# A change to a kernel

A Trainium2 kernel in Tile for eight cores. Each change is traced through the code before it is run; then its result is given, and at the end why.

## The inputs

From the reference program:

~~~python
D_MODEL = 1024
BATCH = 1
SEQ = 512
DEPTH = 2
DEC_BATCH = 1
DEC_SEQ = 256
PAST_LEN = 128
A_GROUPS = ((128, 1), (512, 4), (2048, 16))
A_HEADS = 8
A_HEAD_DIM = 64
A_WIDTH = A_HEADS * A_HEAD_DIM
A_QKV_W = len(A_GROUPS) * A_WIDTH
B_HEADS = 4
B_DK = 128
B_DV = 256
B_KW = B_HEADS * B_DK
B_VW = B_HEADS * B_DV
B_GATE_RANK = 16
B_GATE_TAU = 16.0
B_CHUNK = 64
D_FF = 4 * D_MODEL
EPS = 1e-6
NEG = -1e30
IN_SPLITS = [A_QKV_W, A_QKV_W, A_QKV_W,
             B_KW, B_KW, B_VW, B_VW,
             B_GATE_RANK, B_GATE_RANK,
             D_MODEL, D_MODEL]
IN_COLS = int(sum(IN_SPLITS))
IN_SPLIT_POINTS = [int(c) for c in np.cumsum(IN_SPLITS)[:-1]]
kernel_name = "hybrid_dilated_gla_encoder"
_drawn_inputs = setup_float32
def setup_float32(seed: int = 0) -> dict:
    key = jax.random.key(0)
    ks = jax.random.split(key, 16)
    f32 = jnp.float32
    def nrm(k, shape, scale):
        return jax.random.normal(k, shape, f32) * scale
    return {
        "x_prompt": nrm(ks[0], (BATCH, SEQ, D_MODEL), 1.0),
        "x_sample": nrm(ks[1], (DEC_BATCH, DEC_SEQ, D_MODEL), 1.0),
        "norm_mix_g": 1.0 + nrm(ks[2], (DEPTH, D_MODEL), 0.02),
        "w_in": nrm(ks[3], (DEPTH, D_MODEL, IN_COLS), D_MODEL ** -0.5),
        "gla_w_gate_fwd": nrm(ks[4], (DEPTH, B_GATE_RANK, B_KW), B_GATE_RANK ** -0.5),
        "gla_b_gate_fwd": nrm(ks[5], (DEPTH, B_KW), 0.1),
        "gla_w_gate_bwd": nrm(ks[6], (DEPTH, B_GATE_RANK, B_KW), B_GATE_RANK ** -0.5),
        "gla_b_gate_bwd": nrm(ks[7], (DEPTH, B_KW), 0.1),
        "gla_norm_g": 1.0 + nrm(ks[8], (DEPTH, B_DV), 0.02),
        "w_branch_a": nrm(ks[9], (DEPTH, A_WIDTH, D_MODEL), A_WIDTH ** -0.5),
        "w_branch_b": nrm(ks[10], (DEPTH, B_VW, D_MODEL), B_VW ** -0.5),
        "w_out": nrm(ks[11], (DEPTH, D_MODEL, D_MODEL), D_MODEL ** -0.5),
        "norm_ffn_g": 1.0 + nrm(ks[12], (DEPTH, D_MODEL), 0.02),
        "w_ff1": nrm(ks[13], (DEPTH, D_MODEL, D_FF), D_MODEL ** -0.5),
        "w_ff2": nrm(ks[14], (DEPTH, D_FF, D_MODEL), D_FF ** -0.5),
        "final_norm_g": 1.0 + nrm(ks[15], (D_MODEL,), 0.02),
    }
def setup_float32(seed=0):
    import zlib
    import numpy as np
    out = dict(_drawn_inputs(seed))
    spreads = {}
    factors = {'norm_mix_g': 2.862,
     'gla_b_gate_fwd': 3.953,
     'gla_b_gate_bwd': 4.224,
     'gla_norm_g': 6.832,
     'final_norm_g': 8.11,
     'norm_ffn_g': 8.0}
    for name, (base, spread) in spreads.items():
        noise = np.random.default_rng([zlib.crc32(name.encode()), seed]).standard_normal(out[name].shape)
        drawn = base * np.exp(spread * noise) if base else spread * noise
        out[name] = __import__('jax').numpy.asarray(drawn.astype(out[name].dtype))
    for name, factor in factors.items():
        out[name] = (out[name] * factor).astype(out[name].dtype)
    return out
def setup_inputs():
    return {k: jnp.asarray(v).astype(jnp.bfloat16) for k, v in setup_float32(0).items()}
~~~

## The kernel

This version passes the check below. Parts that the changes do not touch are left out, as marked.

~~~python
import concourse.bass as bass
import concourse.tile as tile
from concourse import mybir
BF = mybir.dt.bfloat16
F32 = mybir.dt.float32
I32 = mybir.dt.int32
U16 = mybir.dt.uint16
ALU = mybir.AluOpType
ACT = mybir.ActivationFunctionType
AX = mybir.AxisListType
GROUPS = [list(range(8))]
D = 1024
# ... lines 13 to 31 left out
    pass
class Event:
    def __init__(self):
        self.t = None
class Req:
    def __init__(self, eng, *need, gap=0.0):
        self.eng, self.need, self.gap = eng, need, gap
def pe(cost, *need):
    return Req((("PE", cost),), *need)
def dv(n, *need, k=1, half=False):
    return Req((("V", k * (0.067 + n / (1920.0 if half else 960.0))),), *need)
def ac(n, *need, k=1):
# ... lines 44 to 49 stand in the diff
    return Req(((None, 0.0),), *need, gap=t)
class Weave:
    SEM = 0.2
    def __init__(self):
        self.seqs = []
        self.free_at = dict.fromkeys(("PE", "V", "S", "G", None), 0.0)
        self.avail = {}
        self.refs = {}
        self.start = self.end = 0.0
        self.got, self.eng = [], None
        self.credit = 0.0
        self.load_next = None
        self.kids = {}
    def add(self, gen, prio, name="", at=None):
        q = Stream()
        q.gen, q.prio, q.name, q.k = gen, prio, name, 0
        q.ready, q.last, q.req = (self.end, self.eng, None) if at is None else (at, None, None)
# ... lines 67 to 78 left out
    def when(self, q):
        r = q.req
        lag = LAG.get((q.name, q.k), 0.0)
        tags, t0 = [], q.ready + r.gap + lag
        for alts in r.need:
# ... lines 84 to 90 left out
            t0 = max(t0, best[0])
            tags.append(best[1])
        best = None
        for eng, cost in r.eng:
# ... lines 95 to 99 left out
    def run(self):
        while self.seqs:
# ... lines 102 to 122 left out
                    w, q = w2, q2
            t, eng, cost, tags = w
            self.start, self.end, self.got, self.eng = t, t + cost, tags, eng
            for tag in tags:
                self.avail[tag] = None
            if eng:
                if eng == "PE":
                    self.credit = min(self.credit + self.end - self.free_at[eng], 1.0)
                    while self.credit > 0.0:
                        used = self.load_next()
                        if not used:
                            break
                        self.credit -= used / 0.85
                self.free_at[eng] = self.end
            q.ready, q.last = self.end, eng
            q.k += 1
            self.step(q)
def kernel(tc, ins, outs):
    nc = tc.nc
    V, S, G, PE, SY = nc.vector, nc.scalar, nc.gpsimd, nc.tensor, nc.sync
    with (
        tc.sbuf_pool(name="const", bufs=1) as cp,
# ... lines 145 to 148 left out
    ):
        S.preload_act_table_set("natural_log_exp_and_others")
        TG = 256
        deferred, hold = [], [None]
        MM = ("mm0", "mm1")
        def cd_ps(shape, dt=F32):
            return pp.tile(shape, dt, name="cd", tag="cd")
        streams, groups = [], []
        for nm, key, T in (("P", "x_prompt", 512), ("S", "x_sample", 256)):
# ... lines 158 to 168 left out
        for g in groups:
            g.xn = ap.tile([128, 2, D], BF, name=f"xn{g.nm}", tag=f"xf{g.nm}")
# ... lines 171 to 199 left out
        S.dma_start(out=vec[0:8, :], in_=ins["norm_mix_g"][0].rearrange("(r p) -> r p", p=128))
        S.dma_start(out=vec[8:9, :], in_=ins["norm_mix_g"][1:2, bass.ds(pid_s * 128, 128)])
        S.dma_start(out=vec[9:11, :], in_=ins["norm_ffn_g"][:, :])
        S.dma_start(out=vec[11:12, :], in_=ins["final_norm_g"][:].rearrange("(r p) -> r p", p=128))
        S.dma_start(out=vec[16:18, :], in_=ins["gla_norm_g"][:, :])
        def load_in_weights(l):
# ... lines 206 to 213 left out
            if l == 0:
                load_x(groups[1])
            load(out=wT[:, :, 384:512], in_=w[:, :, bass.ds(4608 + half_pid * 128, 128)])
            load(out=wT[:, :, 512:640], in_=w[:, :, bass.ds(5120 + half_pid * 128, 128)])
            if l == 0:
                load_x(groups[2])
            for j, base in ((5, 6656), (6, 7712), (7, 8736)):
# ... lines 221 to 227 stand in the diff
            wg = wp.tile([128, 2, 128], BF, name="wg", tag=f"wg{l}")
            V.memset(wg[:], 0.0)
            load(out=wg[0:16, 0, :], in_=ins["gla_w_gate_fwd"][l])
# ... lines 231 to 234 left out
        def load_mid(l):
# ... lines 236 to 244 left out
        def load_ffn(l):
# ... lines 246 to 261 left out
        load_ffn(0)
        identf = cp.tile([128, 128], F32, name="identf")
        G.memset(identf[:], 1.0)
        G.affine_select(out=identf[:], in_=identf[:], pattern=[[-1, 128]], compare_op=ALU.is_equal, fill=0.0, base=0, channel_multiplier=1)
        ident = cp.tile([128, 128], BF, name="ident")
        V.tensor_copy(ident[:], identf[:])
        onesb = cp.tile([128, 128], BF, name="onesb")
        V.memset(onesb[:], 1.0)
        onesf = cp.tile([128, 128], F32, name="onesf")
# ... lines 271 to 276 stand in the diff
        V.tensor_copy(gm0[:], vps[:, 0:8])
        for g in groups:
            g.xg = ap.tile([128, 8, TG], BF, name=f"xg{g.nm}")
            g.ssg = ap.tile([8, TG], BF, name=f"ssg{g.nm}")
            g.xres = ap.tile([128, TG], F32, name=f"xres{g.nm}")
            g.rs_b = ap.tile([128, TG], F32, name=f"rsb{g.nm}")
            g.rs_c = ap.tile([128, 4], F32, name=f"rsc{g.nm}")
        def ps_tile(shape, dt=F32, i=0):
            tag = weave.got[i]
            return pp.tile(shape, dt, name="ps", tag=tag), tag
        def evict_copy(out, in_):
            if weave.eng == "V":
# ... lines 289 to 294 stand in the diff
        EV = 10.5
        def par(view, j):
            return view.rearrange("p (i c) -> p c i", c=2)[:, j, :]
        def norm_scales(g, k, rows=True, cols=True, rows_pow=-0.5):
            ss = g.ssg
            yield pe(0.13 * rows + 0.1 * cols, ("cd",))
# ... lines 301 to 309 left out
            if cols:
                yield ac(4, k=2)
                S.activation(g.rs_c[:], pc, ACT.Ln, scale=1.0 / D, bias=eps_c[:])
                S.activation(g.rs_c[:], g.rs_c[:], ACT.Exp, scale=-0.5)
            if rows:
                yield ac(TG)
                S.activation(g.rs_b[:], ps[:, 0:TG], ACT.Ln, scale=1.0 / D, bias=eps_c[:])
                weave.free(tag)
                yield ac(TG)
                S.activation(g.rs_b[:], g.rs_b[:], ACT.Exp, scale=rows_pow)
            else:
                weave.free(tag)
        def first_transposes(g):
            for q in range(2):
                yield pe(0.85, MM)
                pt, tag = ps_tile([128, 4, TG], BF)
                for b in range(2):
                    for i in range(4):
                        PE.transpose(pt[:, i, b * 128:(b + 1) * 128], g.xn[:, b, (4 * q + i) * 128:(4 * q + i + 1) * 128], ident[:])
# ... lines 329 to 337 stand in the diff
        def norm(g, l):
            yield E(f"x{l}", g.nm)
            if l == 0:
                ss = rp.tile([128, 2], F32, name="ss0", tag=f"ss0{g.nm}", bufs=1)
                junk = rp.tile([128, D], BF, name="junk", tag="F1S0", bufs=1)
                for b in range(2):
                    yield ac(D)
                    S.activation(junk[:], g.xn[:, b, :], ACT.Square, accum_out=ss[:, b:b + 1])
                yield dv(128, k=2)
                dg = rp.tile([128, 2, 128], BF, name="dg", tag=f"dg{g.nm}", bufs=1)
                for b in range(2):
                    V.tensor_scalar(dg[:, b, :], ident[:], ss[:, b:b + 1], None, ALU.mult)
                yield pe(0.2, ("cd",))
                ps, tag = ps_tile([128, TG])
                for b in range(2):
                    PE.matmul(ps[:, b * 128:(b + 1) * 128], lhsT=onesb[:], rhs=dg[:, b, :], start=True, stop=True)
                yield dv(TG)
                V.tensor_copy(g.ssg[0:1, :], ps[0:1, :])
# ... lines 356 to 378 stand in the diff
            G.iota(i128[:], pattern=[[-1, 128]], base=128, channel_multiplier=1)
            near = rp.tile([128, 3, 128], F32, name="near", tag="pr0", bufs=1)
            wide = [rp.tile([128, 2, 384], F32, name="wide", tag=f"sb{h}", bufs=1) for h in range(2)]
            dist = [near[:, i, :] for i in range(3)] + [wide[h][:, j, :] for h in range(2) for j in range(2)]
# ... lines 383 to 396 stand in the diff
            mpen = rp.tile([128, 2, 128], F32, name="mpen", tag="ptS0", bufs=1)
            mi = rp.tile([128, 2, 128], I32, name="mi", tag="ptS1", bufs=1)
            for gi, m in ((0, 1), (1, 7)):
                yield dv(128, k=2)
                V.tensor_scalar(mi[:, gi, :], i128[:], m, None, ALU.bitwise_and)
                V.tensor_scalar(mpen[:, gi, :], mi[:, gi, :], 0.5, -1e30, ALU.is_gt, ALU.mult)
            pen = rp.tile([128, 384], F32, name="pen", tag="pr1", bufs=1)
            for i, dh in enumerate((0, 1, -1)):
                yield ac(128)
                S.activation(dist[i], dist[i], ACT.Abs)
                for gi in (1, 2):
# ... lines 408 to 414 left out
                    for st in streams:
                        n0 = 2 if st.ng == 1 else 3
                        for h in range(st.ng):
                            hh = h - dh
                            if not 0 <= hh < st.ng:
                                continue
                            for j in range(2):
# ... lines 422 to 427 left out
                                else:
                                    G.tensor_copy(dst, first)
            for h in range(2):
                for j in range(2):
                    d_ = dist[3 + 2 * h + j]
                    yield ac(384)
                    S.activation(d_, d_, ACT.Abs)
                    yield dv(384)
                    V.tensor_scalar(pen[:], d_, 64.5, -1e30, ALU.is_gt, ALU.mult)
                    yield dv(384)
# ... lines 438 to 458 stand in the diff
            st.kB = rp.tile([128, T], BF, name="kB", tag=f"kB{nm}", bufs=1)
            st.gr = rp.tile([128, 3, T], BF, name="gr", tag=f"gr{nm}", bufs=1)
        def banks(g, l):
            if g.nm != "S0" and (l == 0 or E("att0", "S").t is not None):
                return MM + ("O", "S")
            return MM
        def tiles_T(g, l, js, evict):
# ... lines 466 to 475 left out
        def rs_wide(g, p0, p1, n):
            return g.rs_b[p0:p1, :].unsqueeze(1).to_broadcast([p1 - p0, n, TG])
# ... lines 478 to 511 left out
        def evict_vC(g, l, ps, tag):
            st = g.st
            yield E(f"n{l}", g.nm)
            for j in range(2):
                yield ac(128)
                S.activation(st.vC[:, 2 * g.h + j, :, 64:128], ps[:, j, :].rearrange("p (g e) -> p g e", g=2), ACT.Copy, scale=g.rs_c[:, 2 + j:3 + j])
            weave.free(tag)
            done_a(st, l)
# ... lines 520 to 529 stand in the diff
            if tally(f"a{l}", st.nm, 3 * st.ng):
                mark(f"a{l}", st.nm)
                child(open_mix(st, l), 0.5, f"open{l}{st.nm}")
        def project(g, l):
            st, wN = g.st, WT[l].get("wN")
            yield E(f"x{l}", g.nm)
            yield E(f"in{l}")
# ... lines 537 to 569 left out
        def gates_ab(st, l):
            T = st.T
            yield E(f"wr{l}", st.nm)
            for k in (2, 1):
# ... lines 574 to 586 stand in the diff
        def gates_r(st, l):
            yield E("vc")
            st.sg = rp.tile([128, 3, st.T], BF, name="sg", tag=f"sg{st.nm}", bufs=1)
# ... lines 590 to 602 stand in the diff
            st.wr = rp.tile([128, T], BF, name="wr", tag=f"wr{st.nm}", bufs=1)
            V.scalar_tensor_tensor(st.wr[:], st.gr[:, 0, :], vc[:, 16 + l:17 + l], st.sg[:, 0, :], ALU.mult, ALU.mult)
            mark(f"wr{l}", st.nm)
        def attention(st, l):
            yield E("tables")
            yield E(f"a{l}", st.nm)
            yield pause(0.0, ("O",))
            st.O = pp.tile([128, st.ng, 2, 128], F32, name="O", tag="O")
# ... lines 611 to 614 left out
        def att_block(st, g, l, j):
            h = g.h
            k0, n0 = (0, 2) if st.ng == 1 else (h, 3)
            O = st.O[:, h]
            keys = [(0, None, k0 * 128, n0 * 128)]
            for gi in (1, 2):
                for hh in range(st.ng):
                    keys.append((gi, hh, None, 128))
            Wd = (n0 + 2 * st.ng) * 128
            yield pe(Wd / 1950.0 + 0.1, ("S",))
# ... lines 625 to 632 stand in the diff
            sb = rp.tile([128, Wd], F32, name="sb", tag=btag, bufs=1)
            m = rp.tile([128, 1], F32, name="m", tag="m" + btag, bufs=1)
            V.tensor_tensor_reduce(sb[:], sp[:, 0:Wd], st.bias[:, 2 * h + j, :], 0.125, -3e38, ALU.add, ALU.max, m[:])
            V.tensor_scalar(m[:], m[:], -1.0, None, ALU.mult)
            weave.free(stag)
            yield ac(Wd + 130, ("pr0", "pr1"))
            rtag = weave.got[0]
            pr = rp.tile([128, Wd], BF, name="pr", tag=rtag, bufs=1)
            S.activation(pr[:], sb[:], ACT.Exp, bias=m[:])
            weave.free(btag)
            yield pe(0.065 * Wd / 128, ("pt",))
            pt, ttag = ps_tile([128, Wd], BF)
            for c in range(Wd // 128):
                PE.transpose(pt[:, c * 128:(c + 1) * 128], pr[:, c * 128:(c + 1) * 128], ident[:])
# ... lines 647 to 658 left out
            if tally(f"att{l}", g.nm, 2):
                yield ac(TG)
                rl = rp.tile([128, 2, 128], F32, name="rl", tag=f"rl{g.nm}", bufs=1)
# ... lines 662 to 674 left out
                wait(st.cc, 2 + 4 * h, [g.oa[:]])
# ... lines 676 to 683 left out
        def open_mix(st, l):
# ... lines 685 to 687 left out
            for g in st.groups:
                g.og = ap.tile([128, 8, TG], BF, name="og", tag=f"oh{g.nm}")
                g.oa = ap.tile([128, 8, 128], BF, name="oa", tag=f"oa{g.nm}")
                g.mg = ap.tile([128, 8, TG], BF, name="mg", tag=f"xf{g.nm}")
# ... lines 692 to 706 left out
        def gla(st, l):
            T, nb, nm = st.T, st.nb, st.nm
# ... lines 709 to 723 left out
            cs = st.cs
            mid = cs[:, :, 64:T:128]
            sta = cs[:, :, 0:T:128]
            end = cs[:, :, 128:T + 1:128]
            ex, U = [None, None], [None, None]
            qe = rp.tile([128, 2, T], BF, name="qe", tag=f"qe{nm}", bufs=1)
            ke = rp.tile([128, 2, T], BF, name="ke", tag=f"ke{nm}", bufs=1)
            sa = rp.tile([128, 2, nb, 128], BF, name="sa", tag=f"sa{nm}", bufs=1)
            ed = rp.tile([128, 3, 2, nb], F32, name="ed", tag=f"ed{nm}", bufs=1)
            def decay(d):
                yield pe(T / 1950.0, ("g", "pt"))
                z, tag = ps_tile([128, T])
                PE.matmul(z[:], lhsT=wg[:, d, :], rhs=lrT[:], start=True, stop=True)
# ... lines 737 to 766 stand in the diff
                kp, tag = ps_tile([128, nb, 128], BF)
                for n in range(nb):
                    PE.transpose(kp[:, n, :], ke[:, d, n * 128:(n + 1) * 128], ident[:])
                yield either(T, half=True)
                kn = rp.tile([128, nb, 128], BF, name="kn", tag=f"kn{nm}{d}", bufs=1)
                evict_copy(kn[:], kp[:])
                weave.free(tag)
                yield ev("ed")
# ... lines 775 to 788 left out
                for k in range(1, nb):
                    n = k if d == 0 else nb - 1 - k
                    cur = U[d][:, n - 1 if d == 0 else n + 1, :]
                    if k != nb - 1:
                        yield dv(128)
                        V.scalar_tensor_tensor(U[d][:, n, :], cur, ed[:, 2, d, n:n + 1], U[d][:, n, :], ALU.mult, ALU.add)
                    child(state(d, n, cur), p, f"sa{l}{nm}")
            def edges():
                yield dv(4, k=3)
                V.tensor_tensor(ed[:, 0], mid, sta, ALU.subtract)
# ... lines 799 to 812 stand in the diff
            def state(d, n, cur):
                yield Req((("V", 0.2), ("S", 0.29)))
                if weave.eng == "V":
                    V.tensor_scalar(sa[:, d, n, :], cur, ed[:, d, d, n:n + 1], None, ALU.mult)
                else:
                    S.activation(sa[:, d, n, :], cur, ACT.Copy, scale=ed[:, d, d, n:n + 1])
                if tally(f"sa{l}", nm, 2 * (nb - 1)):
# ... lines 820 to 822 left out
            yield ev("ke")
            yield ev("qe")
            yield pe(0.134 * nb, ("S",))
            at, tag = ps_tile([128, 2, nb, 128])
            for d in range(2):
                for n in range(nb):
# ... lines 829 to 837 stand in the diff
            o, otag = ps_tile([128, T])
            for n in range(nb):
                c0, c1 = n * 128, (n + 1) * 128
                ms = [(st.nat[:, n, 128:256], ats[:, n, :])]
                if n > 0:
                    ms.append((sa[:, 0, n, :], qe[:, 0, c0:c1]))
                if n < nb - 1:
                    ms.append((sa[:, 1, n, :], qe[:, 1, c0:c1]))
# ... lines 846 to 856 left out
            row = rp.tile([1, T], BF, name="row", tag=f"kn{nm}0", bufs=1)
# ... lines 858 to 868 left out
            st.rB = rp.tile([128, T], F32, name="rB", tag=f"F2{nm}1", bufs=1)
# ... lines 870 to 875 left out
            for g in st.groups:
                child(share_b(g, l), p, f"pb{l}{g.nm}")
        def values(st, l, o, otag):
            yield E(f"wr{l}", st.nm)
            yield dv(st.T)
            st.t1 = rp.tile([128, st.T], F32, name="t1", tag=f"F2{st.nm}0", bufs=1)
            V.tensor_tensor(st.t1[:], o[:], st.wr[:], ALU.mult)
            weave.free(otag, 2)
            mark(f"t1{l}", st.nm)
# ... lines 885 to 893 stand in the diff
            mark(f"og{l}", g.nm, LAT["og"])
        def merge(g, l):
            st = g.st
            pr = 3 + 10 * (g.nm == "S0")
            yield E(f"og{l}", g.nm)
            yield E(f"mid{l}")
# ... lines 900 to 904 left out
            tb = rp.tile([128, TG], F32, name="tb", tag=f"tb{g.nm}", bufs=1)
# ... lines 906 to 915 left out
            for r in range(8):
                for k in range(2):
                    p0 = 64 * k
                    PE.matmul(ya[k][0][:], lhsT=wa[p0:p0 + 64, r, :], rhs=g.oa[p0:p0 + 64, r, :], start=(r == 0), stop=(r == 7))
            yield E(f"gab{l}", st.nm)
            ta = rp.tile([128, TG], F32, name="ta", tag=f"ta{g.nm}", bufs=1)
            for k in range(2):
                yield dv(128)
# ... lines 924 to 932 stand in the diff
            yield pause(LAT["mg"])
            yield pe(1.05, ("cd",))
            ps, tag = ps_tile([128, TG])
            for r in range(8):
                PE.matmul(ps[:], lhsT=wo[:, r, :], rhs=g.mg[:, r, :], start=(r == 0), stop=(r == 7))
            yield E("res", g.nm)
            yield dv(TG)
            V.tensor_tensor(g.xres[:], g.xres[:], ps[:], ALU.add)
# ... lines 941 to 944 left out
        def spread_x(g, gain, prio, key):
            cc, i = g.cc_x, g.slot_x
            def sent():
                if tally(key, g.nm, 2):
                    wait(cc, i, [g.xg[:], g.ssg[:]])
# ... lines 950 to 973 left out
        def ffn(g, l):
# ... lines 975 to 977 left out
            hid = ap.tile([128, 4, TG], BF, name="hid", tag=f"oh{g.nm}")
            fp = ap.tile([128, 8, TG], BF, name="fp", tag=f"xf{g.nm}")
            def act(ps, tag, f):
                yield either(2 * TG, ("rel0", "rel1"))
                rtag = weave.got[0]
                rl = rp.tile([128, 2, TG], BF, name="rel", tag=rtag, bufs=1)
                if weave.eng == "V":
                    V.tensor_scalar(rl[:], ps[:], 0.0, None, ALU.max)
# ... lines 986 to 993 stand in the diff
            def out(ps, tag, d):
                yield either(2 * TG)
                evict_copy(fp[:, d:d + 2, :], ps[:])
                weave.free(tag)
                if tally(f"fp{l}", g.nm, 4):
                    child(ffn_end(g, l, fp), 5 + (g.nm == "S0"), f"end{l}{g.nm}")
# ... lines 1000 to 1015 left out
            yield E(f"hid{l}", g.nm)
            for d in range(0, 8, 2):
                yield pe(1.05, MM)
                ps, tag = ps_tile([128, 2, TG])
                for k in range(2):
                    for f in range(4):
                        PE.matmul(ps[:, k, :], lhsT=w2[:, f, (d + k) * 128:(d + k + 1) * 128], rhs=hid[:, f, :], start=(f == 0), stop=(f == 3))
                child(out(ps, tag, d), EV, f"out{l}{g.nm}")
            drop(l, "ffn")
        def ffn_end(g, l, fp):
            yield E(f"rs{l}", g.nm)
            yield pl()
            g.fs = rp.tile([128, TG], BF, name="fs", tag=f"fs{g.nm}", bufs=1)
            with tc.collective(replica_groups=GROUPS, shared_outs=[g.fs[:], g.xg[:], g.ssg[:]], shared_ins=[fp[:]], sems=2, stream=f"{g.nm}B") as cc:
                i1 = cc.remote_dma_broadcast_einops(g.fs[:], fp[:].rearrange("p r t -> p (r t)"), remote_sem=cc.sems[0],
# ... lines 1031 to 1042 stand in the diff
        def finish(g):
            yield E("x2", g.nm)
            yield from norm_scales(g, 8, rows=False)
            out = outs[0 if g.st.nm == "P" else 1]
            def half(pt, tag, ot, b, eng):
                if eng == "V":
                    yield dv(560)
                    V.tensor_scalar(ot[:, 0:560], pt[:, 0:560], g.rs_c[:, b:b + 1], None, ALU.mult)
# ... lines 1051 to 1054 left out
                if tally(f"ot{b}", g.nm, 2):
                    SY.dma_start(out=out[0, g.t0 + b * 128:g.t0 + (b + 1) * 128, :], in_=ot[:])
            for b in range(2):
                yield pe(0.5, MM)
                pt, tag = ps_tile([128, D], BF)
                for r in range(8):
                    PE.transpose(pt[:, r * 128:(r + 1) * 128], g.xg[:, r, b * 128:(b + 1) * 128], ident[:])
                ot = rp.tile([128, D], BF, name="ot", tag=dict(P0="sb", P1="ptS", S0="pr")[g.nm] + str(b), bufs=1)
                for eng in "VS":
# ... lines 1064 to 1070 stand in the diff
        def E(*key):
            return events.setdefault(key, Event())
        def mark(*key):
            key, t = (key[:-1], key[-1]) if isinstance(key[-1], float) else (key, 0.0)
            E(*key).t = weave.end + Weave.SEM + t
        def tally(what, nm, n):
            left[what, nm] = left.get((what, nm), 0) + 1
            return left[what, nm] == n
        def drop(l, what):
            left[l, what] = left.get((l, what), 0) + 1
            try_loads()
        def hook(what, g):
            hooks.add((what, g.nm))
            try_loads()
        def try_loads():
            for what, when, run in (("in", ("ffn0", "P0"), load_in1), ("mid", ("ffn0", "P0"), load_mid), ("ffn", ("ffn0", "P0"), load_ffn)):
                if left.get((0, what)) == 3 and when in hooks and what not in loaded:
                    loaded.add(what)
                    hold[0] = deferred
                    run(1)
                    hold[0] = None
                    deferred.append(lambda what=what: mark(f"{what}1", 3.0))
        def load_in1(l):
            WT[1]["wT"], WT[1]["wN"] = load_in_weights(1)
            WT[1]["wg"] = load_gates(1)
        hooks, loaded = set(), set()
        vc = cp.tile([128, 32], F32, name="vc")
        def residuals():
            yield E("n0", "P1")
            yield pe(0.05, ("cd",))
            ps, tag = ps_tile([128, 32])
            PE.matmul(ps[:], lhsT=vec[:], rhs=ident[0:32, 0:32], start=True, stop=True)
# ... lines 1103 to 1105 left out
            mark("vc")
            yield E("b0", "P")
            for g in groups:
                yield pause(6.0)
                yield pe(0.15, ("cd",))
                pt, tag = ps_tile([128, TG], BF)
                for b in range(2):
                    PE.transpose(pt[:, b * 128:(b + 1) * 128], g.xo[:, b, :], ident[:])
                yield ac(TG)
                S.copy(g.xres[:], pt[:])
                weave.free(tag)
# ... lines 1117 to 1123 stand in the diff
                late = st.nm == "S"
                weave.add(gla(st, l), 1 + 10 * late, name=f"gla{l}{st.nm}", at=0.0)
                weave.add(attention(st, l), 2 + 10 * late, name=f"attn{l}{st.nm}", at=0.0)
            for g in groups:
                weave.add(merge(g, l), 3 + 10 * (g.nm == "S0"), name=f"mrg{l}{g.nm}", at=0.0)
                weave.add(norm(g, l), 0, name=f"nrm{l}{g.nm}", at=0.0)
                weave.add(project(g, l), 21 + 10 * (g.nm == "S0"), name=f"prj{l}{g.nm}", at=0.0)
        weave.add(residuals(), 0, name="res", at=0.0)
        weave.add(tables(), 25, name="tables", at=0.0)
        with tc.manual_schedule(engines={mybir.EngineType.PE, mybir.EngineType.Pool, mybir.EngineType.DVE, mybir.EngineType.Activation}):
            weave.run()
~~~

## The check

Each version is built for the chip and then run in the instruction-level simulator with its race detector on. The run must end, and the outputs must be finite and agree with the reference within bounds. A version can fail by a data race, a semaphore race, a deadlock, NaN or inf, wrong values, a read of memory that it has not written, or a refusal by the build. The simulator fills memory that was never written with NaN and refuses most reads of bytes that still belong to an earlier tile. Tile gives a tile its slot at its first write; tiles of one tag take their slots in the order in which the code first writes them, while other ready work may be reordered; a deadlock over slots is found when the kernel is built.

## Change 1, to the kernel above

~~~diff
--- before.py
+++ after.py
@@ -44,6 +44,8 @@
     return Req((("S", k * (0.15 + n / 1400.0)),), *need)
 def either(n, *need, half=False):
     return Req((("V", 0.067 + n / (1920.0 if half else 960.0)), ("S", 0.15 + n / 1400.0)), *need)
+def light(n, *need, half=False):
+    return Req((("V", 0.067 + n / (1920.0 if half else 960.0)), ("G", 0.2 + n / 900.0)), *need)
 def pl():
     return Req((("G", 0.4),))
 def pause(t, *need):
@@ -221,7 +223,7 @@
                 load(out=wT[:, :, j * 128:(j + 1) * 128], in_=w[:, :, bass.ds(base + pid * 128, 128)])
             colsN(224, 3584, 64)
             colsN(288, 4096, 64)
-            for j, base in enumerate((0, 1536, 512, 2048, 1024, 2560)):
+            for j, base in enumerate((0, 512, 1536, 2048, 1024, 2560)):
                 load(out=wT[:, :, j * 64:(j + 1) * 64], in_=w[:, :, bass.ds(base + pid * 64, 64)])
             return wT, wN
         def load_gates(l):
@@ -271,6 +273,11 @@
         V.memset(onesf[:], 1.0)
         eps_c = cp.tile([128, 1], F32, name="eps_c")
         V.memset(eps_c[:], EPS)
+        zero = cp.tile([128, 512], BF, name="zero")
+        V.memset(zero[:], 0.0)
+        wps = pp.tile([128, 512], F32, name="ps", tag="mm0")
+        for _ in range(9):
+            PE.matmul(wps[:], lhsT=zero[:, 0:128], rhs=zero[:], start=True, stop=True)
         vps = cd_ps([128, 8])
         PE.matmul(vps[:, 0:8], lhsT=vec[0:8, :], rhs=ident[0:8, 0:8], start=True, stop=True)
         gm0 = cp.tile([128, 8], F32, name="gm0")
@@ -289,6 +296,8 @@
                 V.tensor_copy(out, in_)
             else:
                 S.copy(out, in_)
+        def vg():
+            return V if weave.eng == "V" else G
         def child(gen, prio, what):
             n = weave.kids[what] = weave.kids.get(what, -1) + 1
             weave.add(gen, prio, name=f"{what}#{n}")
@@ -329,9 +338,12 @@
                 child(first_evict(g, q, pt, tag), EV, f"fev{g.nm}")
         def first_evict(g, q, pt, tag):
             for i in range(4):
-                yield dv(TG - 72)
+                yield either(TG)
                 r = 4 * q + i
-                V.tensor_scalar(g.xg[:, r, :], pt[:, i, :], gm0[:, r:r + 1], None, ALU.mult)
+                if weave.eng == "V":
+                    V.tensor_scalar(g.xg[:, r, :], pt[:, i, :], gm0[:, r:r + 1], None, ALU.mult)
+                else:
+                    S.activation(g.xg[:, r, :], pt[:, i, :], ACT.Copy, scale=gm0[:, r:r + 1])
             weave.free(tag)
             if tally("t0", g.nm, 2):
                 mark("t0", g.nm)
@@ -356,23 +368,12 @@
                 weave.free(tag)
             yield from norm_scales(g, 8 if l else 1)
             mark(f"n{l}", g.nm)
-        mask = cp.tile([128, 2, 128], U16, name="mask")
+        mask = cp.tile([128, 128], U16, name="mask")
         sel = cp.tile([8, 128], BF, name="sel")
         for st in streams:
             n0 = 2 if st.ng == 1 else 3
             st.bias = cp.tile([128, st.nb, (n0 + 2 * st.ng) * 128], BF, name=f"bias{st.nm}")
         def tables():
-            yield E("t0", "P0")
-            yield pause(0.5)
-            mf32 = cp.tile([128, 128], F32, name="mf32")
-            G.affine_select(out=mf32[:], in_=onesf[:], pattern=[[1, 128]], compare_op=ALU.is_ge, fill=0.0, base=0, channel_multiplier=-1)
-            G.tensor_copy(mask[:, 0, :], mf32[:])
-            G.affine_select(out=mf32[:], in_=onesf[:], pattern=[[-1, 128]], compare_op=ALU.is_gt, fill=0.0, base=0, channel_multiplier=1)
-            G.tensor_copy(mask[:, 1, :], mf32[:])
-            self8 = rp.tile([8, 8, 128], BF, name="self8", tag="F1S1", bufs=1)
-            G.memset(self8[:], 1.0)
-            G.affine_select(out=self8[:], in_=self8[:], pattern=[[-2, 4], [0, 2], [0, 128]], compare_op=ALU.is_ge, fill=0.0, base=0, channel_multiplier=1)
-            G.affine_select(out=self8[:], in_=self8[:], pattern=[[2, 4], [0, 2], [0, 128]], compare_op=ALU.is_ge, fill=0.0, base=1, channel_multiplier=-1)
             sl_i = cp.tile([128, 24], F32, name="sl_i")
             G.iota(sl_i[:], pattern=[[1, 24]], base=1, channel_multiplier=0, allow_small_or_imprecise_dtypes=True)
             i128 = cp.tile([128, 128], I32, name="i128")
@@ -383,14 +384,25 @@
             dists = [(128, 256 * dh, 2, -2) for dh in (0, 1, -1)] + [(384, 128 * h + j, 2, -1) for h in range(2) for j in range(2)]
             for i, (n, base, cm, step) in enumerate(dists):
                 G.iota(dist[i], pattern=[[step, n]], base=base, channel_multiplier=cm, allow_small_or_imprecise_dtypes=True)
-            yield pause(6.0)
+            mf32 = cp.tile([128, 128], F32, name="mf32")
+            G.affine_select(out=mf32[:], in_=onesf[:], pattern=[[-1, 128]], compare_op=ALU.is_gt, fill=0.0, base=0, channel_multiplier=1)
+            G.tensor_copy(mask[:], mf32[:])
+            for st in streams:
+                G.memset(st.nat[:, :, 0:64], 1.0)
+                G.memset(st.nat[:, :, 288:384], 0.0)
+                G.memset(st.nat[:, :, 288:289], 1.0)
+                G.memset(st.vC[:, :, :, 0:64], 1.0)
+                G.memset(st.cs[:, :, 0:1], 0.0)
+            self8 = rp.tile([8, 8, 128], BF, name="self8", tag="F1S1", bufs=1)
+            G.memset(self8[:], 1.0)
+            G.affine_select(out=self8[:], in_=self8[:], pattern=[[-2, 4], [0, 2], [0, 128]], compare_op=ALU.is_ge, fill=0.0, base=0, channel_multiplier=1)
+            G.affine_select(out=self8[:], in_=self8[:], pattern=[[2, 4], [0, 2], [0, 128]], compare_op=ALU.is_ge, fill=0.0, base=1, channel_multiplier=-1)
+            yield pause(2.5)
             yield ac(24)
             sl_all = cp.tile([128, 24], F32, name="sl_all")
             S.activation(sl_all[:], sl_i[:], ACT.Exp, scale=-0.23104906018664842)
-            yield dv(16)
+            yield dv(1, k=3)
             pidv = V.partition_id()
-            V.tensor_copy(sel[:], self8[:, bass.ds(pidv, 1), :].rearrange("p o f -> p (o f)"))
-            yield dv(1, k=3)
             nsl = cp.tile([128, 3], F32, name="nsl")
             for gi in range(3):
                 V.tensor_scalar(nsl[:, gi:gi + 1], sl_all[:, bass.ds(pidv + 8 * gi, 1)], -8.0, None, ALU.mult)
@@ -438,21 +450,15 @@
                     V.scalar_tensor_tensor(streams[0].bias[:, 2 * h + j, 0:384], d_, nsl[:, 0:1], pen[:], ALU.mult, ALU.add)
                     if h == 0:
                         G.tensor_copy(streams[1].bias[:, j, 0:256], streams[0].bias[:, j, 0:256])
+            yield dv(128)
+            V.tensor_copy(sel[:], self8[:, bass.ds(pidv, 1), :].rearrange("p o f -> p (o f)"))
             mark("tables")
         for st in streams:
             T, nb, nm = st.T, st.nb, st.nm
-            st.qT = ap.tile([128, 3, T], BF, name=f"qT{nm}")
-            st.kT = ap.tile([128, 3, T], BF, name=f"kT{nm}")
+            st.qk = ap.tile([128, 4, T], BF, name=f"qk{nm}")
             st.nat = ap.tile([128, nb, 384], BF, name=f"nat{nm}")
             st.vC = ap.tile([128, nb, 2, 128], BF, name=f"vC{nm}")
             st.cs = ap.tile([128, 2, T + 1], F32, name=f"cs{nm}")
-            G.memset(st.nat[:, :, 0:64], 1.0)
-            G.memset(st.nat[:, :, 288:384], 0.0)
-            G.memset(st.nat[:, :, 288:289], 1.0)
-            G.memset(st.vC[:, :, :, 0:64], 1.0)
-            G.memset(st.qT[64:128], 0.0)
-            G.memset(st.kT[64:128], 0.0)
-            G.memset(st.cs[:, :, 0:1], 0.0)
         def begin_proj(st):
             T, nm = st.T, st.nm
             st.qB = rp.tile([128, T], BF, name="qB", tag=f"qB{nm}", bufs=1)
@@ -520,10 +526,13 @@
         def evict_a(g, l, ps, tag, js):
             st, n = g.st, len(js)
             yield E(f"n{l}", g.nm)
-            yield dv(n * TG)
-            V.tensor_tensor(st.qT[0:64, js[0]:js[0] + n, g.tok], ps[0:64], rs_wide(g, 0, 64, n), ALU.mult)
-            yield dv(n * TG)
-            V.tensor_tensor(st.kT[0:64, js[0]:js[0] + n, g.tok], ps[64:128], rs_wide(g, 64, 128, n), ALU.mult)
+            if n == 2:
+                yield dv(2 * TG)
+                V.tensor_tensor(st.qk[:, 0:2, g.tok], ps[:], rs_wide(g, 0, 128, 2), ALU.mult)
+            else:
+                for k in range(2):
+                    yield dv(TG)
+                    V.tensor_tensor(st.qk[0:64, 2 + k, g.tok], ps[64 * k:64 * k + 64, 0], g.rs_b[64 * k:64 * k + 64, :], ALU.mult)
             weave.free(tag)
             done_a(st, l)
         def done_a(st, l):
@@ -574,13 +583,13 @@
                 nx = st.gr[:, k, :]
                 e = rp.tile([128, T], F32, name="e", tag=f"er{st.nm}", bufs=1)
                 yield ac(T)
-                S.activation(e[:], nx, ACT.Exp)
-                yield dv(T, half=True)
-                V.tensor_scalar(e[:], e[:], 1e18, None, ALU.min)
+                S.activation(e[:], nx, ACT.Abs)
+                yield ac(T)
+                S.activation(e[:], e[:], ACT.Exp, scale=-1.0)
                 yield ac(T)
                 S.activation(e[:], e[:], ACT.Ln, bias=1.0)
                 yield dv(T)
-                V.tensor_tensor(e[:], e[:], nx, ALU.max)
+                V.scalar_tensor_tensor(e[:], nx, 0.0, e[:], ALU.max, ALU.add)
                 yield ac(T)
                 S.activation(st.sg[:, k, :], e[:], ACT.Exp, scale=-1.0)
             mark(f"gab{l}", st.nm)
@@ -590,13 +599,13 @@
             x, T = st.gr[:, 0, :], st.T
             e = rp.tile([128, T], F32, name="e", tag=f"er{st.nm}", bufs=1)
             yield ac(T)
-            S.activation(e[:], x, ACT.Exp, scale=-1.0)
-            yield dv(T, half=True)
-            V.tensor_scalar(e[:], e[:], 1e18, None, ALU.min)
+            S.activation(e[:], x, ACT.Abs)
+            yield ac(T)
+            S.activation(e[:], e[:], ACT.Exp, scale=-1.0)
             yield ac(T)
             S.activation(e[:], e[:], ACT.Ln, bias=1.0)
             yield dv(T)
-            V.scalar_tensor_tensor(e[:], e[:], -1.0, x, ALU.mult, ALU.min)
+            V.scalar_tensor_tensor(e[:], x, 0.0, e[:], ALU.min, ALU.subtract)
             yield ac(T)
             S.activation(st.sg[:, 0, :], e[:], ACT.Exp)
             yield dv(T)
@@ -625,8 +634,10 @@
             sp, stag = ps_tile([128, 1024])
             o = 0
             for gi, hh, kc, n in keys:
-                rhs = st.kT[:, 0, kc:kc + n] if gi == 0 else par(st.kT[:, gi, hh * TG:(hh + 1) * TG], j)
-                PE.matmul(sp[:, o:o + n], lhsT=par(st.qT[:, gi, g.tok], j), rhs=rhs, start=True, stop=True)
+                rows, i = slice(64, 128) if gi == 1 else slice(0, 64), 2 * (gi == 2)
+                k_ = st.qk[rows, i + 1, :]
+                rhs = k_[:, kc:kc + n] if gi == 0 else par(k_[:, hh * TG:(hh + 1) * TG], j)
+                PE.matmul(sp[:, o:o + n], lhsT=par(st.qk[rows, i, g.tok], j), rhs=rhs, start=True, stop=True)
                 o += n
             yield dv(Wd + 65, ("sb0", "sb1"))
             btag = weave.got[0]
@@ -737,30 +748,30 @@
                 et = rp.tile([128, T], F32, name="e", tag=f"F1{nm}{d}", bufs=1)
                 e = et[:]
                 yield ac(T)
-                S.activation(e, z[:], ACT.Exp, scale=-1.0)
-                yield dv(T, half=True)
-                V.tensor_scalar(e, e, 1e18, None, ALU.min)
+                S.activation(e, z[:], ACT.Abs)
+                yield ac(T)
+                S.activation(e, e, ACT.Exp, scale=-1.0)
                 yield ac(T)
                 S.activation(e, e, ACT.Ln, bias=1.0)
                 yield dv(T)
-                V.scalar_tensor_tensor(e, z[:], -1.0, e, ALU.mult, ALU.max)
+                V.scalar_tensor_tensor(e, z[:], 0.0, e, ALU.min, ALU.subtract)
                 weave.free(tag)
-                yield dv(T)
+                yield dv(2 * T)
                 V.tensor_tensor_scan(cs[:, d, 1:T + 1], onesf[:, 0:1].to_broadcast([128, T]), e, 0.0, ALU.mult, ALU.add)
-                yield dv(T)
+                yield light(T)
                 o = 1 - d
                 bc = rp.tile([128, T], F32, name="bc", tag=f"F2{nm}{d}", bufs=1)
                 ex[d] = rp.tile([128, 2, T], BF, name="ex", tag=f"F1{nm}{d}", bufs=1)
-                V.tensor_tensor(bc[:].rearrange("p (n t) -> p n t", t=128), cs[:, d, o:o + T].rearrange("p (n t) -> p n t", t=128),
+                vg().tensor_tensor(bc[:].rearrange("p (n t) -> p n t", t=128), cs[:, d, o:o + T].rearrange("p (n t) -> p n t", t=128),
                                 mid[:, d, :].unsqueeze(2).to_broadcast([128, nb, 128]), ALU.subtract)
                 if tally(f"bc{l}", nm, 2):
                     child(edges(), p, f"edge{l}{nm}")
                 child(queries(d, bc), p + 0.2, f"qe{l}{nm}")
                 yield ac(T)
                 sg = -1.0 if d == 0 else 1.0
-                S.activation(ex[d][:, 0, :], bc[:], ACT.Exp, scale=-sg / 16)
-                yield dv(T, half=True)
-                V.tensor_tensor(ke[:, d, :], st.kB[:], ex[d][:, 0, :], ALU.mult)
+                S.activation(ex[d][:, 0, :], bc[:], ACT.Exp, scale=sg / 16)
+                yield light(T, half=True)
+                vg().tensor_tensor(ke[:, d, :], st.kB[:], ex[d][:, 0, :], ALU.mult)
                 if tally(f"ke{l}", nm, 2):
                     tell("ke")
                 yield pe(0.065 * nb, ("pt", "cd"))
@@ -799,14 +810,14 @@
                 V.tensor_tensor(ed[:, 1], end, mid, ALU.subtract)
                 V.tensor_tensor(ed[:, 2], end, sta, ALU.subtract)
                 yield ac(16)
-                S.activation(ed[:], ed[:], ACT.Exp, scale=-1.0 / 16)
+                S.activation(ed[:], ed[:], ACT.Exp, scale=1.0 / 16)
                 tell("ed")
             def queries(d, bc):
                 yield ac(T)
                 sg = -1.0 if d == 0 else 1.0
-                S.activation(ex[d][:, 1, :], bc[:], ACT.Exp, scale=sg / 16)
-                yield dv(T, half=True)
-                V.tensor_tensor(qe[:, d, :], st.qB[:], ex[d][:, 1, :], ALU.mult)
+                S.activation(ex[d][:, 1, :], bc[:], ACT.Exp, scale=-sg / 16)
+                yield light(T, half=True)
+                vg().tensor_tensor(qe[:, d, :], st.qB[:], ex[d][:, 1, :], ALU.mult)
                 mark(f"qe{l}{d}", nm)
                 if tally(f"qe{l}", nm, 2):
                     tell("qe")
@@ -829,9 +840,10 @@
                     c0, c1 = n * 128, (n + 1) * 128
                     PE.matmul(at[:, d, n, :], lhsT=ke[:, d, c0:c1], rhs=qe[:, d, c0:c1], start=True, stop=True)
             ats = rp.tile([128, nb, 128], BF, name="ats", tag=f"ats{nm}", bufs=1)
-            for d in range(2):
-                yield dv(T)
-                V.copy_predicated(ats[:], mask[:, d, :].unsqueeze(1).to_broadcast([128, nb, 128]), at[:, d])
+            yield either(T)
+            evict_copy(ats[:], at[:, 0])
+            yield dv(T)
+            V.copy_predicated(ats[:], mask[:].unsqueeze(1).to_broadcast([128, nb, 128]), at[:, 1])
             weave.free(tag)
             yield ev("sa")
             yield pe(0.067 * (3 * nb - 2), ("g",))
@@ -885,9 +897,9 @@
         def share_b(g, l):
             st = g.st
             yield E(f"t1{l}", st.nm)
-            yield dv(TG)
+            yield light(TG)
             pb = rp.tile([128, TG], BF, name="pb", tag=f"gx{g.nm}", bufs=1)
-            V.tensor_tensor(pb[:], st.t1[:, g.tok], st.rB[:, g.tok], ALU.mult)
+            vg().tensor_tensor(pb[:], st.t1[:, g.tok], st.rB[:, g.tok], ALU.mult)
             yield pl()
             gather(st.cc, 1 + 4 * g.h, g.og[:], pb[:])
             wait(st.cc, 1 + 4 * g.h, [g.og[:]])
@@ -924,9 +936,9 @@
                 V.tensor_tensor(ta[:, k * 128:(k + 1) * 128], ya[k][0][:], st.sg[:, 1, g.t0 + k * 128:g.t0 + (k + 1) * 128], ALU.mult)
                 weave.free(ya[k][1])
             yield E(f"tb{l}", g.nm)
-            yield dv(TG)
+            yield light(TG)
             mgd = rp.tile([128, TG], BF, name="mgd", tag=f"gx{g.nm}", bufs=1)
-            V.tensor_tensor(mgd[:], ta[:], tb[:], ALU.add)
+            vg().tensor_tensor(mgd[:], ta[:], tb[:], ALU.add)
             yield pl()
             gather(st.cc, 3 + 4 * g.h, g.mg[:], mgd[:])
             wait(st.cc, 3 + 4 * g.h, [g.mg[:]])
@@ -986,8 +998,8 @@
                 else:
                     S.activation(rl[:], ps[:], ACT.Relu)
                 weave.free(tag)
-                yield dv(2 * TG, half=True)
-                V.tensor_tensor(hid[:, f:f + 2, :], rl[:], rl[:], ALU.mult)
+                yield light(2 * TG, half=True)
+                vg().tensor_tensor(hid[:, f:f + 2, :], rl[:], rl[:], ALU.mult)
                 weave.free(rtag)
                 if tally(f"hid{l}", g.nm, 2):
                     mark(f"hid{l}", g.nm)
@@ -1031,12 +1043,12 @@
                                                     reduce="R p (S f) -> S p f", op=ALU.add)
                 cc.wait_inc(cc.sems[0], i1, acquire=[g.fs[:]], acquire_for_writing=[fp[:]])
             g.cc_x, g.slot_x = cc_of(cc, 2), 1
-            yield pause(LAT["rs"])
-            yield dv(TG)
+            yield pause(LAT[f"rs{l}"])
+            yield light(TG)
             t2 = rp.tile([128, TG], F32, name="t2", tag=f"ta{g.nm}", bufs=1)
-            V.tensor_tensor(t2[:], g.fs[:], g.rs_b[:], ALU.mult)
-            yield dv(TG)
-            V.tensor_tensor(g.xres[:], g.xres[:], t2[:], ALU.add)
+            vg().tensor_tensor(t2[:], g.fs[:], g.rs_b[:], ALU.mult)
+            yield light(TG)
+            vg().tensor_tensor(g.xres[:], g.xres[:], t2[:], ALU.add)
             spread_x(g, vc[:, 8:9] if l == 0 else vc[:, 11:12], 5 + (g.nm == "S0"), f"x{l + 1}")
             if l == 1:
                 weave.add(finish(g), 40, name=f"fin{g.nm}")
@@ -1064,7 +1076,7 @@
                     child(half(pt, tag, ot, b, eng), EV, f"fin{eng}{g.nm}")
         P_, S_ = streams
         P0, P1, S0 = groups
-        LAT = dict(ss=3.0, og=3.2, oa=2.8, mg=3.2, xg=2.4, rs=7.5)
+        LAT = dict(ss=3.0, og=3.0, oa=2.8, mg=3.2, xg=1.8, rs0=5.0, rs1=3.6)
         weave = Weave()
         weave.load_next = load_next
         events, left = {}, {}
@@ -1117,7 +1129,7 @@
                 mark("res", g.nm)
         for what in ("in", "mid", "ffn"):
             mark(f"{what}0")
-        for g, t in zip(groups, (3.0, 6.0, 12.0)):
+        for g, t in zip(groups, (5.0, 8.0, 14.0)):
             mark("x0", g.nm, t)
         for l in range(2):
             for st in streams:
~~~

### Trace

1. Hunks in order.
 - `light()` offers V or G.
 - `wT` q/k columns are reordered to bases 0, 512, 1536, 2048, 1024, 2560.
 - `zero` and `wps` (tag `mm0`) are added, with nine matmuls.
 - `vg()` is added.
 - `first_evict` may run on V or S.
 - `mask` drops to one plane. The memsets of `nat`, `vC` and `cs`, plus `self8` (tag `F1S1`), move inside `tables`. The `sel` copy moves to its end.
 - `qT`/`kT` become `qk [128,4,T]`, and their zeroing is removed.
 - `evict_a` and the score matmuls of `att_block` use the new rows.
 - The sigmoids are rewritten with Abs, and the sign of `cs` flips.
 - `ats` is evicted by a copy and then a predicated copy.
 - `light` is applied to `bc`, `ke`, `qe`, `pb`, `mgd`, `hid`, `t2` and `xres`.
 - `LAT` and the `x0` times change.

2. Column order. Slot 0 is q0, 1 is q1, 2 is k0, 3 is k1, 4 is q2, 5 is k2, each 64 wide. The 128-wide tiles are therefore (q0|q1), (k0|k1), (q2|k2). With n == 2, `st.qk[:, 0:2, g.tok]` receives q0|q1 in plane 0 and k0|k1 in plane 1. With n == 1, k=0 puts `ps[0:64]` (q2) in plane 2 and k=1 puts `ps[64:128]` (k2) in plane 3, both on rows 0:64. This needs js (0,1) and (2,), which is set in lines left out. `3 * st.ng` events per stream fits two q/k evictions plus vC.

3. Readers of `qk`. `rows, i = slice(64, 128) if gi == 1 else slice(0, 64), 2 * (gi == 2)`. gi 0 reads planes 0 and 1 on rows 0:64. gi 1 reads planes 0 and 1 on rows 64:128. gi 2 reads planes 2 and 3 on rows 0:64. Rows 64:128 of planes 2 and 3 are never written; are they read? No, gi 2 stops at row 64. Values are right, and the removed zeroing is not missed.

4. Where do these matmuls land? `sp` is `[128, 1024]` F32, 4096 bytes, so two banks of 512 columns. In stream P the keys are:
 - gi 0: 384 columns at 0..383, contraction rows 0:64
 - gi 1, hh 0: 384..511, rows 64:128
 - gi 1, hh 1: 512..639, rows 64:128
 - gi 2, hh 0: 640..767, rows 0:64
 - gi 2, hh 1: 768..895, rows 0:64

 Bank 0 gets a row-0 matmul followed directly by a row-64 matmul. Bank 1 gets row 64 followed directly by row 0. In stream S, 256+128+128 = 512 columns lie in one bank, with row tiles 0, 64, 0. All outputs span 128 partitions, so every quadrant is shared.

5. Does anything order them? Before the change every stationary operand was `st.qT[:, gi, ...]` with all 128 partitions, rows 64:128 zeroed, so one full-height tile served all. Now K = 64 with start partitions 0 and 64 selects two different row tiles. The Trainium skill's PSUM page states that different row tiles may not access one bank at the same time, that the hardware does not arbitrate, and that two such writes of one tiling mode in one bank × quadrant raise `PSUM_COLLISION` at four or more columns. Its TensorE page says matmuls of distinct row groups run concurrently, starting about 4 ns apart, while a 128-column stream lasts over 50 ns. The loop `for gi, hh, kc, n in keys:` issues them back to back on PE with no wait and nothing between. Both are TensorE matmuls, so Tile gives queue order only, which does not separate row tiles. The disjoint columns do not help: the conflict is by bank. `start=True` on each clears only bits, and nothing accumulates, so that part is harmless.

6. Comparison with `merge`: `lhsT=wa[p0:p0+64, r, :]` also alternates rows 0 and 64, but writes `ya[k][0]`, a separate PSUM tile per half. There the row tiles have separate banks; in `sp` they do not. The suspicion of step 5 stands.

7. `wps`: 2048 bytes, one bank of tag `mm0`. It is unread, and `zero` is memset first. Its last matmul releases the slot. Legal.

8. `light` on G: is any operand in PSUM? `bc` reads `cs` and `mid`; `ke` and `qe` read `kB`, `qB` and `ex`; `pb` reads `t1` and `rB`; `mgd` reads `ta` and `tb`; `hid` reads `rl`; `t2` reads `fs` and `rs_b`; `xres` reads itself and `t2`. All are SBUF tiles. `vg()` is evaluated right after its own yield, so `weave.eng` is V or G. Closed.

9. Signs. `e = min(z,0) - ln(1+exp(-|z|))` is log sigmoid, the negative of the old value. `cs` is negative, and the scales become `sg / 16`, `-sg / 16` and `1.0 / 16`. All three printed exponentials flip, so the factors are unchanged. In `gates_ab`, `max(nx,0) + ln(1+exp(-|nx|))` is softplus, then `scale=-1.0`: same as before. In `gates_r`, `min(x,0) - e` then Exp is sigmoid. Exp of a non-positive number cannot overflow, so dropping the 1e18 clamp is safe.

10. `ats`: the copy fills all of `at[:, 0]`, then mask p > column takes `at[:, 1]`. The old masks were column >= p and p > column, so the result is equal. The first write covers every element of `ats`.

11. `tables`: the memsets of `nat`, `vC` and `cs` stand before its first yield; the producers' generators start with waits on events. How `add` steps a generator is left out. `vC` memset columns 0:64 are disjoint from the evicted 64:128.

12. `self8` holds `F1S1` until the `sel` copy at the end of `tables`, and `et` of stream S, d = 1, uses `F1S1`. If the weave emitted that `et` first, its slot would wait for a later V instruction. The same move asks whether `gla` reads `sel` before it is written. The opening waits of `gla` and the readers of `sel` are left out, so neither is decided here. `attention` waits for `E("tables")`, so `pr0`, `pr1`, `sb0` and `sb1` close.

13. `LAT[f"rs{l}"]` yields `rs0` and `rs1`, both defined. `first_evict` on S uses a `[128,1]` scale, legal, with PSUM input and SBUF output.

14. Weighing. The arithmetic, the layout and the G operands hold. The `F1S1` and `sel` timing is only possible and rests on unseen lines. The score matmuls of every attention block put row tiles 0 and 64 back to back in one PSUM bank, on every schedule, with no ordering between them. The forecast is a PSUM bank conflict in the first `att_block`; the remaining doubt is whether the race detector models conflicts between two PE row tiles.

Verdict before the run: it fails with a data race (chance of passing: 40 in 100).

### Result

The version failed with a data race.

~~~text
concourse.bass_interp.WorkerRaceCondition: Worker process crashed during simulation: 1 (exit code 1), 2 (exit code 1), 3 (exit code 1), 4 (exit code 1), 5 (exit code 1), 6 (exit code 1), 7 (exit code 1), 8 (exit code 1)
Worker 1 raised bass_rust.PsumBankConflict: PSUM bank conflict (core 0): PE WRITE(ps_844) and the earlier PE WRITE(ps_844) both use PSUM bank 4, partitions 0-31, and nothing orders them: the earlier instruction is PE instruction #634 and engine PE is only synchronized with PE instructions through #560. PSUM collision: two Tensor Engine matmuls from different row tiles (stationary operands at SBUF partitions 0 and 64, tiling mode 64x128) write the same PSUM bank quadrant (partitions 0-127 and 0-127) without ordering. The PE array runs different row tiles of one tiling mode concurrently; on trn2 [cut]
Prior Instruction I-845 :  PE Matmult out=[dt.float32@ps_844_set:[[1024, 128], [1, 384]]] in=[dt.bfloat16@qkP_226_set+512:[[2048, 64], [1, 384]], dt.bfloat16@qkP_226_set:[[2048, 64], [2, 128]]] start_tensor_calc=True stop_tensor_calc=True tile_size=(64, 128) tile_position=(0, 0) ldweights=False  layer=timed_kernel
Current Instruction I-846 :  PE Matmult out=[dt.float32@ps_844_set+384:[[1024, 128], [1, 128]]] in=[dt.bfloat16@qkP_226_set+131584:[[2048, 64], [2, 128]], dt.bfloat16@qkP_226_set+131072:[[2048, 64], [2, 128]]] start_tensor_calc=True stop_tensor_calc=True tile_size=(64, 128) tile_position=(64, 0) ldweights=False  layer=timed_kernel
Prior Instruction Traceback:
File "kernel.py", line 1146, in kernel
weave.run()
File "kernel.py", line 141, in run
self.step(q)
File "kernel.py", line 78, in step
q.req = next(q.gen)
File "kernel.py", line 640, in att_block
PE.matmul(sp[:, o:o + n], lh
~~~

## Trying a fix

Steps 4 and 5 found this fault: I-845 and I-846 are the gi 0 and first gi 1 matmuls into bank 4, row tiles 0 and 64. Here each row tile gets its own bank. With group 2 on rows 64:128, they split at column 512.

~~~diff
--- before.py
+++ after.py
@@ -533,5 +533,5 @@
                 for k in range(2):
                     yield dv(TG)
-                    V.tensor_tensor(st.qk[0:64, 2 + k, g.tok], ps[64 * k:64 * k + 64, 0], g.rs_b[64 * k:64 * k + 64, :], ALU.mult)
+                    V.tensor_tensor(st.qk[64:128, 2 + k, g.tok], ps[64 * k:64 * k + 64, 0], g.rs_b[64 * k:64 * k + 64, :], ALU.mult)
             weave.free(tag)
             done_a(st, l)
@@ -633,7 +633,7 @@
             yield pe(Wd / 1950.0 + 0.1, ("S",))
             sp, stag = ps_tile([128, 1024])
-            o = 0
+            o = 512 - n0 * 128
             for gi, hh, kc, n in keys:
-                rows, i = slice(64, 128) if gi == 1 else slice(0, 64), 2 * (gi == 2)
+                rows, i = slice(64, 128) if gi > 0 else slice(0, 64), 2 * (gi == 2)
                 k_ = st.qk[rows, i + 1, :]
                 rhs = k_[:, kc:kc + n] if gi == 0 else par(k_[:, hh * TG:(hh + 1) * TG], j)
@@ -644,5 +644,5 @@
             sb = rp.tile([128, Wd], F32, name="sb", tag=btag, bufs=1)
             m = rp.tile([128, 1], F32, name="m", tag="m" + btag, bufs=1)
-            V.tensor_tensor_reduce(sb[:], sp[:, 0:Wd], st.bias[:, 2 * h + j, :], 0.125, -3e38, ALU.add, ALU.max, m[:])
+            V.tensor_tensor_reduce(sb[:], sp[:, o - Wd:o], st.bias[:, 2 * h + j, :], 0.125, -3e38, ALU.add, ALU.max, m[:])
             V.tensor_scalar(m[:], m[:], -1.0, None, ALU.mult)
             weave.free(stag)
~~~

Group 0 fills columns 128..511 in P and 256..511 in S. Groups 1 and 2 start at 512 and end at 1024 or 768, so row tiles 0 and 64 never share a bank. The reduction reads the same Wd contiguous columns in the bias order. The q2 eviction now shifts from rows 0:64 to 64:128. No tile grows and no yield changes. The main risk is a later fault that the stop in `att_block` hid. Chance of passing: 83 in 100.

The patched version passed the check.

The patched version was not run on a chip. The patch cures the fault: all row-64 output lies in its own bank, with no added wait. The change's packed `qk`, its four planes and its removed zeroing all stay, and nothing in the printed code is given up. The two hunks that place the `sp` columns and the one that moves q2 and k2 were not tested apart.

## Why change 1 failed

The deciding rule is on the Trainium skill's PSUM page and in the message: different row tiles of one tiling mode may not write one bank × quadrant unordered, and neither disjoint columns nor PE queue order separates them. Before the change every score matmul read all 128 partitions of `qT` and `kT`, with rows 64:128 zeroed, so one full-height tile served all. A chip would be harmed: the page reports error 1004 for such writes at four or more fp32 columns.

The trace in hindsight. Steps 4 and 5 decided it, and they hold: the column layout of `sp`, then the two row tiles in one bank with only queue order. The result settles step 14's doubt whether the detector models "conflicts between two PE row tiles": it does. Step 1 is wrong in one detail on which nothing turned: `self8` already stood inside `tables`, and only its place there changed. Step 2 relied on js set in left-out lines. Step 12 left the `F1S1` slot and the `sel` order undecided. The failing version's build finished, so it had no slot deadlock, and the patched version's pass settles the `sel` order as well. Step 6's contrast, one PSUM tile per half in `merge`, is the principle that the repair applies within one two-bank tile.

To carry over. When an edit replaces full-height matmul operands by row slices at different start partitions, list for each output its row tile, its 2 KiB bank and its quadrants. Two row tiles of one tiling mode must not write one bank × quadrant with no more than queue order between the writes, even with disjoint columns.
